# A change to a kernel

A Trainium2 kernel in Tile. Each change is traced through the code before it is run; then its result is given, and at the end why.

## The inputs

From the reference program:

~~~python
D_MODEL = 1024
BATCH = 1
SEQ = 512
DEPTH = 2
CHUNK = 64
Q_BLOCK = 128
N_A_LAYERS = DEPTH // 2
N_B_LAYERS = DEPTH - N_A_LAYERS
A_HEADS = 8
A_HEAD_DIM = D_MODEL // (2 * A_HEADS)
B_HEADS = 16
B_HEAD_DIM = D_MODEL // B_HEADS
LEFT_CHUNKS = 8
BAND_CHUNKS = LEFT_CHUNKS + 1
MAX_REL_DIST = 256
D_FF = -(-8 * D_MODEL // (3 * 256)) * 256
ROPE_THETA = 10000.0
LN_EPS = 1e-5
SUBLN_EPS = 1e-5
DEEPNORM_ALPHA = (2 * DEPTH) ** 0.25
DEEPNORM_BETA = (8 * DEPTH) ** -0.25
kernel_name = "yoco_diffattn_chunkband_deepnorm"
_drawn_inputs = setup_inputs
def setup_inputs(seed: int = 0) -> dict:
    key = jax.random.key(seed)
    ks = jax.random.split(key, 14)
    f32 = jnp.float32
    d = D_MODEL
    nrm = lambda k, shape, sc: jax.random.normal(k, shape, f32) * sc
    return {
        "x": nrm(ks[0], (BATCH, SEQ, d), 1.0),
        "a_w_qkv": nrm(ks[1], (N_A_LAYERS, d, 3 * d), d ** -0.5),
        "a_lambda": nrm(ks[2], (N_A_LAYERS, 4, A_HEAD_DIM), 0.1),
        "a_subln_g": 1.0 + nrm(ks[3], (N_A_LAYERS, 2 * A_HEAD_DIM), 0.02),
        "a_w_o": nrm(ks[4], (N_A_LAYERS, d, d), d ** -0.5 * DEEPNORM_BETA),
        "kv_w": nrm(ks[5], (d, 2 * d), d ** -0.5),
        "b_w_q": nrm(ks[6], (N_B_LAYERS, d, d), d ** -0.5),
        "b_rel_bias": nrm(ks[7], (N_B_LAYERS, B_HEADS, 2 * MAX_REL_DIST + 1), 0.2),
        "b_w_o": nrm(ks[8], (N_B_LAYERS, d, d), d ** -0.5 * DEEPNORM_BETA),
        "ln_g": 1.0 + nrm(ks[9], (DEPTH, 2, d), 0.02),
        "ln_b": nrm(ks[10], (DEPTH, 2, d), 0.02),
        "ffn_w_in": nrm(ks[11], (DEPTH, d, 2 * D_FF), d ** -0.5),
        "ffn_w_out": nrm(ks[12], (DEPTH, D_FF, d), D_FF ** -0.5 * DEEPNORM_BETA),
    }
def setup_inputs(seed=0):
    import zlib
    import numpy as np
    out = dict(_drawn_inputs(seed))
    spreads = {}
    factors = {'a_subln_g': 22.816, 'b_rel_bias': 7.216}
    for name, (base, spread) in spreads.items():
        noise = np.random.default_rng([zlib.crc32(name.encode()), seed]).standard_normal(out[name].shape)
        drawn = base * np.exp(spread * noise) if base else spread * noise
        out[name] = __import__('jax').numpy.asarray(drawn.astype(out[name].dtype))
    for name, factor in factors.items():
        out[name] = (out[name] * factor).astype(out[name].dtype)
    return out
~~~

## The kernel

This version passes the check below.

~~~python
import math
from contextlib import ExitStack
import numpy as np
import concourse.bass as bass
import concourse.tile as tile
from concourse import mybir
from concourse._compat import with_exitstack
from concourse.masks import make_identity
F32 = mybir.dt.float32
F32R = mybir.dt.float32r
BF16 = mybir.dt.bfloat16
AF = mybir.ActivationFunctionType
ALU = mybir.AluOpType
AX = mybir.AxisListType
P = 128
S = 512
D = 1024
NT = S // P
KT = D // P
HA = 8
HB = 16
DFF = 2816
NF = DFF // P
HALF = 512
ALPHA = 4 ** 0.25
LN_EPS = 1e-5
SUBLN_EPS = 1e-5
LAMBDA_INIT = 0.8 - 0.6 * math.exp(-0.3 * 0)
SCALE = 64 ** -0.5
NEG = -(2.0 ** 100)
EXT = 640
NRAW = 3
ET = mybir.EngineType
MANUAL = {ET.PE, ET.Activation, ET.DVE, ET.Pool, ET.SP}
NSPL = 4
AHEAD = 2
HELD = 6
FA = ((1000.0, 1500.0, 300.0), (700.0, 1200.0, 100.0), 26, (1000.0, 1800.0, 1500.0))
FB = ((1300.0, 1600.0, 1000.0), (1300.0, 1600.0, 1000.0), 26, (1300.0, 1600.0, 1000.0))
@with_exitstack
def trunk(ctx, tc, x, a_w_qkv, a_lambda, a_subln_g, a_w_o, kv_w, b_w_q, b_rel_bias, b_w_o,
          ln_g, ln_b, ffn_w_in, ffn_w_out, cos_t, sin_t, out):
    nc = tc.nc
    PS = bass.MemoryType.PSUM
    const = ctx.enter_context(tc.tile_pool(name="const", bufs=1))
    small = ctx.enter_context(tc.tile_pool(name="small", bufs=4))
    resid = ctx.enter_context(tc.tile_pool(name="resid", bufs=4))
    lnp = ctx.enter_context(tc.tile_pool(name="lnp", bufs=1))
    wraw = ctx.enter_context(tc.tile_pool(name="wraw", bufs=NRAW))
    wspl = ctx.enter_context(tc.tile_pool(name="wspl", bufs=NSPL))
    psp = ctx.enter_context(tc.tile_pool(name="psp", bufs=2, space=PS))
    dram = ctx.enter_context(tc.tile_pool(name="dram", bufs=1, space=bass.MemoryType.DRAM))
    def bank(tag, name):
        return psp.tile([P, HALF], F32, tag=tag, name=name)
    def pair(name):
        return psp.tile([P, 2, HALF], F32, tag="sc", name=name)
    clk = [0.0]
    pending = []
    def mm(out_, lhsT, rhs, start, stop, cost=1.0):
        nc.tensor.matmul(out_, lhsT, rhs, start=start, stop=stop)
        clk[0] += cost * (out_.free_size() / 2.4 + 3)
    def transpose(out_, in_):
        nc.tensor.transpose(out_, in_, ident)
        clk[0] += 109
    def later(ns, fn):
        pending.append((clk[0] + ns, len(pending), fn))
    def tick(everything=False):
        while pending:
            first_ = min(pending, key=lambda p_: p_[0])
            if first_[0] > clk[0] and not everything:
                break
            pending.remove(first_)
            first_[2]()
    def now(gen):
        for _ in gen:
            tick()
    def weave(main, fill):
        credit = 0.0
        def more():
            at = clk[0]
            if next(fill, None) is None:
                return None
            tick()
            return clk[0] - at
        for want in main:
            if callable(want):
                while not want():
                    credit += more()
                continue
            tick()
            credit -= want
            while credit < 0:
                got = more()
                if not got:
                    credit = 0.0
                    break
                credit += got
        now(fill)
    ident = const.tile([P, P], F32, name="ident")
    make_identity(nc, ident)
    mexp = const.tile([P, 1], F32, name="mexp")
    nc.gpsimd.memset(mexp, -0.5)
    ind = const.tile([1, P], BF16, name="ind")
    nc.vector.memset(ind[:, 0:64], 1.0)
    nc.vector.memset(ind[:, 64:P], 0.0)
    negrow = const.tile([1, 64], BF16, name="negrow")
    nc.vector.memset(negrow, NEG)
    xTh = const.tile([P, KT, S], F32R, name="xTh")
    xTl = const.tile([P, KT, S], F32R, name="xTl")
    plan, order = {}, []
    def chunk(key, w, k0, nk, c0, n, pool=False):
        order.append(key)
        plan[key] = (w.rearrange("(k p) n -> p k n", p=P)[:, k0:k0 + nk, c0:c0 + n], [nk, n], pool)
    def plan_cols(key, w, c0, pool=False):
        chunk(key, w, 0, KT, c0, P, pool)
    def plan_out(name, w, nk, held):
        for h in range(2):
            for c in range(nk // 2):
                chunk(f"{name}_{h}_{c}", w, 2 * c, 2, h * HALF, HALF, h == 1 and c >= (nk - held) // 2)
    def plan_ffn(l):
        for f in range(NF):
            plan_cols(f"g{l}_{f}", ffn_w_in[l], f * P, f < 2)
            plan_cols(f"u{l}_{f}", ffn_w_in[l], DFF + f * P, f < 2)
        plan_out(f"fo{l}", ffn_w_out[l], NF, HELD)
    def plan_values(name, w, c0, g, pool=False):
        for c in range(2):
            chunk(f"{name}_{g}_{c}", w, 4 * c, 4, c0 + g * 256, 256, pool)
    w_qkv = a_w_qkv[0]
    def plan_qk_a(h):
        plan_cols(f"q{h}", w_qkv, h * P)
        plan_cols(f"k{h}", w_qkv, D + h * P, h > 1)
    def plan_qk_b(p):
        plan_cols(f"bq{p}", b_w_q[0], p * P, p == 0)
        plan_cols(f"bk{p}", kv_w, p * P, p == 0)
    FILL_A = [("qk", 2), ("qk", 3), ("v", 2), ("qk", 4), ("qk", 5), ("v", 3), ("qk", 6), ("qk", 7)]
    FILL_B = [("qk", 2), ("qk", 3), ("v", 2), ("qk", 4), ("qk", 5), ("v", 3), ("qk", 6), ("qk", 7)]
    plan_values("va", w_qkv, 2 * D, 0)
    plan_qk_a(0)
    plan_values("va", w_qkv, 2 * D, 1)
    plan_qk_a(1)
    for kind, i in FILL_A:
        plan_qk_a(i) if kind == "qk" else plan_values("va", w_qkv, 2 * D, i, True)
    plan_out("oa", a_w_o[0], KT, KT)
    plan_ffn(0)
    plan_qk_b(0)
    plan_values("vb", kv_w, D, 0)
    plan_qk_b(1)
    plan_values("vb", kv_w, D, 1)
    for kind, i in FILL_B:
        plan_qk_b(i) if kind == "qk" else plan_values("vb", kv_w, D, i, True)
    plan_out("ob", b_w_o[0], KT, KT)
    plan_ffn(1)
    raws, splits = {}, {}
    state = {"raw": 0, "split": 0, "live": 0, "taken": 0}
    def fetch():
        i = state["raw"]
        if i < len(order):
            src, shape, _ = plan[order[i]]
            raws[i] = wraw.tile([P] + shape, F32, tag="raw", name=f"raw_{order[i]}")
            nc.sync.dma_start(raws[i], src)
            state["raw"] += 1
    def advance():
        while state["live"] < NSPL and state["split"] < min(len(order), state["taken"] + AHEAD):
            i = state["split"]
            key = order[i]
            _, shape, pool = plan[key]
            raw = raws.pop(i)
            hi = wspl.tile([P] + shape, F32R, tag="hi", name=f"hi_{key}")
            nc.scalar.copy(hi, raw)
            lo = wspl.tile([P] + shape, F32R, tag="lo", name=f"lo_{key}")
            (nc.gpsimd if pool else nc.vector).tensor_sub(lo, raw, hi.bitcast(F32))
            splits[key] = (hi, lo)
            state["split"] += 1
            state["live"] += 1
            fetch()
    def take(key):
        assert order[state["taken"]] == key, (order[state["taken"]], key)
        state["taken"] += 1
        advance()
        return splits[key]
    def free(key):
        del splits[key]
        state["live"] -= 1
        advance()
    def feature_major(ps, w, lo=0, hi=S):
        wh, wl = w
        n = 0
        for kt in range(KT):
            for w_, x_ in ((wh, xTh), (wh, xTl), (wl, xTh)):
                mm(ps, w_[:, kt, :], x_[:, kt, lo:hi], start=(n == 0), stop=(n == 3 * KT - 1))
                n += 1
            yield True
    def token_major(ps, sh, sl, wh, wl, first, last):
        for i, (s_, w_) in enumerate(((sh, wh), (sh, wl), (sl, wh))):
            mm(ps, s_, w_, start=(first and i == 0), stop=(last and i == 2))
    def transpose_split(src, t):
        for g in range(2):
            pt = bank("sm", f"xt_ps_{t}_{g}")
            for j in range(4):
                transpose(pt[:, j * P:(j + 1) * P], src[:, (4 * g + j) * P:(4 * g + j + 1) * P])
            pv = pt.rearrange("p (j q) -> p j q", j=4)
            dh = xTh[:, 4 * g:4 * g + 4, t * P:(t + 1) * P]
            dl = xTl[:, 4 * g:4 * g + 4, t * P:(t + 1) * P]
            nc.scalar.copy(dh, pv)
            nc.vector.tensor_sub(dl, pv, dh.bitcast(F32))
    def ln_params(l, i):
        g = lnp.tile([P, D], F32, tag="g", name=f"ln_g_{l}_{i}")
        b = lnp.tile([P, D], F32, tag="b", name=f"ln_b_{l}_{i}")
        nc.sync.dma_start(g, ln_g[l, i:i + 1, :].broadcast_to([P, D]))
        nc.sync.dma_start(b, ln_b[l, i:i + 1, :].broadcast_to([P, D]))
        return g, b
    def residual(y, ps, h, st):
        ys = y[:, h * HALF:(h + 1) * HALF]
        nc.vector.scalar_tensor_tensor(ys, ys, ALPHA, ps, op0=ALU.mult, op1=ALU.add)
        nc.vector.bn_stats(st[:, h, :], ys)
    def layer_norm(y, st, g, b, name, done_=None):
        mv = small.tile([P, 2], F32, tag="mv", name=f"mv_{name}")
        nc.vector.bn_aggr(mv, st)
        rs = small.tile([P, 1], F32, tag="rs", name=f"rs_{name}")
        nc.gpsimd.tensor_scalar_add(rs, mv[:, 1:2], LN_EPS)
        nc.gpsimd.tensor_tensor(rs, rs, mexp, op=ALU.pow)
        for h in range(2):
            sl = slice(h * HALF, (h + 1) * HALF)
            nc.vector.scalar_tensor_tensor(y[:, sl], y[:, sl], mv[:, 0:1], g[:, sl],
                                           op0=ALU.subtract, op1=ALU.mult)
        for h in range(2):
            sl = slice(h * HALF, (h + 1) * HALF)
            nc.vector.scalar_tensor_tensor(y[:, sl], y[:, sl], rs, b[:, sl], op0=ALU.mult, op1=ALU.add)
            if done_:
                done_(sl)
    def project_out(sth, stl, nk, get_xres, banks0, lead, held, gate, ln, tr, name):
        def step(b, t, k, w_, j):
            ts_ = slice(t * P, (t + 1) * P)
            token_major(b, sth(k)[:, ts_], stl(k)[:, ts_], w_[0][:, j, :], w_[1][:, j, :], k == 0, k == nk - 1)
            return True
        b01 = banks0(0)
        ws = []
        for c in range(lead // 2):
            while not gate(2 * c + 1):
                yield True
            ws.append(take(f"{name}_0_{c}"))
            for j in range(2):
                for t in range(2):
                    yield step(b01[t], t, 2 * c + j, ws[c], j)
        while not gate(-1):
            yield True
        b23 = banks0(1)
        for c in range(lead // 2):
            for j in range(2):
                for t in range(2):
                    yield step(b23[t], 2 + t, 2 * c + j, ws[c], j)
            free(f"{name}_0_{c}")
        xres = get_xres()
        for c in range(lead // 2, nk // 2):
            while not gate(2 * c + 1):
                yield True
            w_ = take(f"{name}_0_{c}")
            for j in range(2):
                for t in range(NT):
                    yield step((b01 + b23)[t], t, 2 * c + j, w_, j)
            free(f"{name}_0_{c}")
        sts = []
        for t in range(NT):
            sts.append(small.tile([P, 2, 6], F32, tag="st", name=f"st_{name}_{t}"))
        for t in (2, 3, 0, 1) if lead else range(NT):
            residual(xres[t], (b01 + b23)[t], 0, sts[t])
        pa, pb = pair(f"{name}_1a"), pair(f"{name}_1b")
        banks = [pa[:, 0, :], pa[:, 1, :], pb[:, 0, :], pb[:, 1, :]]
        split = (nk - held) // 2
        for c in range(split):
            w_ = take(f"{name}_1_{c}")
            for j in range(2):
                for t in range(NT):
                    yield step(banks[t], t, 2 * c + j, w_, j)
            free(f"{name}_1_{c}")
        ws = []
        for t in range(NT):
            for i in range(held // 2):
                if t == 0:
                    ws.append(take(f"{name}_1_{split + i}"))
                for j in range(2):
                    yield step(banks[t], t, 2 * (split + i) + j, ws[i], j)
                if t == NT - 1:
                    free(f"{name}_1_{split + i}")
            residual(xres[t], banks[t], 1, sts[t])
            ln(t, xres[t], sts[t])
            if tr and t in (1, 2):
                tr(t - 1, xres[t - 1])
    def swiglu(l, xres, pre, ln, tr):
        with tc.tile_pool(name=f"hp{l}", bufs=1, reuse_waits="tile") as hp, \
                tc.tile_pool(name=f"fp{l}", bufs=2, reuse_waits="tile") as fp:
            hs = [hp.tile([P, 2, S], F32R, name=f"h_{l}_{f}") for f in range(NF)]
            def gate_up(f, gu, w, lo, hi, last):
                n = hi - lo
                for i, nm in enumerate("gu"):
                    now(feature_major(gu[:, i, lo:hi], w[i], lo, hi))
                    if last:
                        free(f"{nm}{l}_{f}")
                sg = fp.tile([P, S], F32, tag="sg", name=f"sg_{l}_{f}_{lo}")
                nc.scalar.activation(sg[:, :n], gu[:, 0, lo:hi], AF.Silu)
                nc.vector.tensor_mul(sg[:, :n], sg[:, :n], gu[:, 1, lo:hi])
                h = hs[f]
                nc.scalar.copy(h[:, 0, lo:hi], sg[:, :n])
                nc.vector.tensor_sub(h[:, 1, lo:hi], sg[:, :n], h[:, 0, lo:hi].bitcast(F32))
            def weights(f):
                return take(f"g{l}_{f}"), take(f"u{l}_{f}")
            pre[0]()
            pairs = [(pair(f"gu_{l}_{f}"), weights(f)) for f in range(2)]
            for f in range(2):
                gate_up(f, *pairs[f], 0, S // 2, False)
            pre[1]()
            for f in range(2):
                gate_up(f, *pairs[f], S // 2, S, True)
            for f in range(2, NF):
                gate_up(f, pair(f"gu_{l}_{f}"), weights(f), 0, S, True)
            def banks0(i):
                return [bank(("sm", "pj")[i], f"f{l}_0_{i}{j}") for j in range(2)]
            now(project_out(lambda k: hs[k][:, 0, :], lambda k: hs[k][:, 1, :], NF, lambda: xres,
                            banks0, 0, HELD, lambda k: True, ln, tr, f"fo{l}"))
    values_done = [0]
    def value_quarter(g, banks, name):
        ws = [take(f"{name}_{g}_{c}") for c in range(2)]
        def part(i):
            for t in (2 * i, 2 * i + 1):
                b = banks[i][:, (t % 2) * 256:(t % 2) * 256 + 256]
                for k in range(KT):
                    ts_ = slice(t * P, (t + 1) * P)
                    w_ = ws[k // 4]
                    token_major(b, xTh[:, k, ts_], xTl[:, k, ts_], w_[0][:, k % 4, :], w_[1][:, k % 4, :],
                                k == 0, k == KT - 1)
                    if t == NT - 1 and k % 4 == 3:
                        free(f"{name}_{g}_{k // 4}")
                    yield True
                nc.scalar.copy(vt[t][:, g * 256:(g + 1) * 256], b)
            if i:
                values_done[0] = g + 1
        return part(0), part(1)
    def value_fill(g, name):
        banks = [bank("pj", f"{name}_ps{i}_{g}") for i in range(2)]
        for p_ in value_quarter(g, banks, name):
            yield from p_
    def scores(sc, q, k, qt):
        kend = (qt + 1) * P
        N = max(kend, 256)
        qs = slice(qt * P, (qt + 1) * P)
        for i, (a, b) in enumerate(((0, 0), (0, 1), (1, 0))):
            for m in range(2):
                ms = slice(m * 64, (m + 1) * 64)
                mm(sc[:, m, :N], q[a][ms, qs], k[b][ms, :N], start=(i == 0), stop=False)
        for m in range(2):
            mm(sc[:, m, kend - 64:kend], ind, negrow, start=False, stop=True)
    xin = []
    for t in range(NT):
        xt = resid.tile([P, D], F32, tag="res", name=f"xin_{t}")
        nc.sync.dma_start(xt, x[0, t * P:(t + 1) * P, :])
        xin.append(xt)
        if t < 2:
            fetch()
    while state["raw"] < NRAW:
        fetch()
    phase = ExitStack()
    oTp = phase.enter_context(tc.tile_pool(name="oTa", bufs=1))
    ap1 = phase.enter_context(tc.tile_pool(name="ap1", bufs=1))
    ap2 = phase.enter_context(tc.tile_pool(name="ap2", bufs=2))
    oTh = oTp.tile([P, KT, S], F32R, name="oTh")
    oTl = oTp.tile([P, KT, S], F32R, name="oTl")
    cosb = ap1.tile([P, S], F32, name="cosb")
    sinb = ap1.tile([P, S], F32, name="sinb")
    nc.sync.dma_start(cosb, cos_t)
    nc.sync.dma_start(sinb, sin_t)
    lam_in = ap1.tile([P, 4, 64], F32, name="lam_in")
    nc.sync.dma_start(lam_in.rearrange("p a b -> p (a b)"),
                      a_lambda.rearrange("o a b -> o (a b)").broadcast_to([P, 256]))
    gsub = ap1.tile([P, P], F32, name="gsub")
    nc.sync.dma_start(gsub, a_subln_g[0:1, :].broadcast_to([P, P]))
    qk = {}
    def qk_a(h):
        res = {}
        def rope(nm, scale, ps):
            r = ap2.tile([P, S], F32, tag="r", name=f"{nm}r_{h}")
            nc.scalar.copy(r, ps)
            sw = ap2.tile([P, S], F32, tag="sw", name=f"{nm}sw_{h}")
            for b in range(4):
                nc.sync.dma_start(sw[b * 32:(b + 1) * 32, :], r[(b ^ 1) * 32:((b ^ 1) + 1) * 32, :])
            rc = ap2.tile([P, S], F32, tag="rc", name=f"{nm}rc_{h}")
            nc.vector.tensor_mul(rc, r, cosb)
            def turn():
                nc.gpsimd.tensor_mul(sw, sw, sinb)
            def add():
                nc.vector.tensor_add(rc, rc, sw)
                hi = ap2.tile([P, S], F32R, tag=nm + "h", name=f"{nm}h_{h}")
                nc.scalar.activation(hi, rc, AF.Copy, scale=scale)
                res[nm + "h"] = hi
            def low():
                hi = res[nm + "h"]
                lo = ap2.tile([P, S], F32R, tag=nm + "l", name=f"{nm}l_{h}")
                nc.vector.scalar_tensor_tensor(lo, rc, scale, hi.bitcast(F32), op0=ALU.mult, op1=ALU.subtract)
                res[nm] = (hi, lo)
                if "q" in res and "k" in res:
                    qk[h] = (res["q"], res["k"])
            later(3500, turn)
            later(5200, add)
            later(6200, low)
        for nm, scale in (("q", SCALE), ("k", 1.0)):
            w = take(f"{nm}{h}")
            ps = bank("pj", f"{nm}_ps_{h}")
            yield from feature_major(ps, w)
            free(f"{nm}{h}")
            rope(nm, scale, ps)
    va, vb = pair("va_ps0"), pair("va_ps1")
    vbank = [va[:, 0, 0:256], va[:, 1, 0:256], vb[:, 0, 0:256], vb[:, 1, 0:256]]
    def first_values(t, c, w_):
        ts_ = slice(t * P, (t + 1) * P)
        for j in range(4):
            k = 4 * c + j
            token_major(vbank[t], xTh[:, k, ts_], xTl[:, k, ts_], w_[0][:, j, :], w_[1][:, j, :],
                        k == 0, k == KT - 1)
    transpose_split(xin[0], 0)
    w0 = take("va_0_0")
    transpose_split(xin[1], 1)
    first_values(0, 0, w0)
    first_values(1, 0, w0)
    w1 = take("va_0_1")
    transpose_split(xin[2], 2)
    first_values(0, 1, w1)
    first_values(1, 1, w1)
    transpose_split(xin[3], 3)
    for t in (2, 3):
        for c, w_ in ((0, w0), (1, w1)):
            first_values(t, c, w_)
    free("va_0_0")
    free("va_0_1")
    vt = []
    for t in range(NT):
        vt.append(resid.tile([P, D], F32, tag="res", name=f"va_{t}"))
    for t in range(NT):
        nc.scalar.copy(vt[t][:, 0:256], vbank[t])
    values_done[0] = 1
    now(qk_a(0))
    now(value_fill(1, "va"))
    lam_m = ap1.tile([P, 2, 64], F32, name="lam_m")
    nc.vector.tensor_mul(lam_m, lam_in[:, 0:4:2, :], lam_in[:, 1:4:2, :])
    lam_s = ap1.tile([P, 2], F32, name="lam_s")
    nc.vector.tensor_reduce(lam_s, lam_m, axis=AX.X, op=ALU.add)
    lam_e = ap1.tile([P, 2], F32, name="lam_e")
    nc.scalar.activation(lam_e, lam_s, AF.Exp)
    nlam = ap1.tile([P, 1], F32, name="nlam")
    nc.vector.tensor_sub(nlam, lam_e[:, 1:2], lam_e[:, 0:1])
    nc.vector.tensor_scalar_add(nlam, nlam, -LAMBDA_INIT)
    nc.vector.tensor_scalar_mul(gsub, gsub, 1.0 - LAMBDA_INIT)
    now(qk_a(1))
    def unit_a(h, qt):
        kend = (qt + 1) * P
        n_ = f"{h}_{qt}"
        q, k = qk[h]
        sc = pair(f"sc_{n_}")
        scores(sc, q, k, qt)
        nm = small.tile([P, 2], F32, tag="nm", name=f"nm_{n_}")
        nc.vector.tensor_reduce(nm, sc[:, :, :kend], axis=AX.X, op=ALU.max, negate=True)
        e = ap2.tile([P, 2, HALF], F32, tag="e", name=f"e_{n_}")
        s = small.tile([P, 2], F32, tag="s", name=f"s_{n_}")
        for m in range(2):
            nc.scalar.activation(e[:, m, :kend], sc[:, m, :kend], AF.Exp, bias=nm[:, m:m + 1],
                                 accum_out=s[:, m:m + 1])
        yield
        r = small.tile([P, 2], F32, tag="r", name=f"r_{n_}")
        nc.vector.reciprocal(r, s)
        c = small.tile([P, 1], F32, tag="c", name=f"c_{n_}")
        nc.vector.scalar_tensor_tensor(c, s[:, 0:1], r[:, 1:2], nlam, op0=ALU.mult, op1=ALU.mult)
        nc.vector.scalar_tensor_tensor(e[:, 0, :kend], e[:, 1, :kend], c, e[:, 0, :kend],
                                       op0=ALU.mult, op1=ALU.add)
        yield
        pt = bank("sm", f"at_{n_}")
        for kt in range(qt + 1):
            transpose(pt[:, kt * P:(kt + 1) * P], e[:, 0, kt * P:(kt + 1) * P])
        aT = ap2.tile([P, HALF], F32, tag="aT", name=f"aT_{n_}")
        nc.scalar.copy(aT[:, :kend], pt[:, :kend])
        yield
        for kt in range(qt + 1):
            mm(pt[:, 0:P], aT[:, kt * P:(kt + 1) * P], vt[kt][:, h * P:(h + 1) * P],
               start=(kt == 0), stop=(kt == qt), cost=4.0)
        sq = ap2.tile([P, P], F32, tag="sq", name=f"sq_{n_}")
        ms = small.tile([P, 1], F32, tag="ms", name=f"ms_{n_}")
        nc.scalar.activation(sq, pt[:, 0:P], AF.Square, scale=r[:, 0:1], accum_out=ms)
        nc.gpsimd.tensor_scalar(ms, ms, 1.0 / P, SUBLN_EPS, op0=ALU.mult, op1=ALU.add)
        rr = small.tile([P, 1], F32, tag="rr", name=f"rr_{n_}")
        nc.gpsimd.tensor_tensor(rr, ms, mexp, op=ALU.pow)
        nc.gpsimd.tensor_tensor(rr, rr, r[:, 0:1], op=ALU.mult)
        yield
        nc.vector.scalar_tensor_tensor(sq, pt[:, 0:P], rr, gsub, op0=ALU.mult, op1=ALU.mult)
        yield
        transpose(pt[:, P:2 * P], sq)
        oh = oTh[:, h, qt * P:(qt + 1) * P]
        nc.scalar.copy(oh, pt[:, P:2 * P])
        nc.vector.tensor_sub(oTl[:, h, qt * P:(qt + 1) * P], pt[:, P:2 * P], oh.bitcast(F32))
        yield
    done = {"o": -1, "s": False}
    def attention_a():
        units = [(h, qt) for h in range(HA) for qt in range(NT)]
        live = {}
        nu = len(units)
        for i in range(nu + 2):
            fs = FA[0] if i < FA[2] else FA[1] if i < nu else FA[3]
            if i < nu:
                h = units[i][0]
                yield lambda: h in qk and 2 * values_done[0] > h
                live[i] = unit_a(*units[i])
                next(live[i])
                done["s"] = i == nu - 1
                yield fs[0]
            if i >= 2:
                next(live[i - 2])
                next(live.pop(i - 2))
                done["o"] = units[i - 2][0] - (units[i - 2][1] < NT - 1)
            if 0 <= i - 1 < nu:
                next(live[i - 1])
                if i < nu:
                    next(live[i])
                yield fs[1]
                next(live[i - 1])
                yield fs[2]
            elif i < nu:
                next(live[i])
    def fill(lst, qkf, name, oproj):
        for kind, i in lst:
            yield from (qkf(i) if kind == "qk" else value_fill(i, name))
        yield from oproj
    def o_proj(oh, ol, res_src, l, name):
        def get_xres():
            del xres[:]
            for t in range(NT):
                xt = resid.tile([P, D], F32, tag="res", name=f"{name}_x_{t}")
                nc.sync.dma_start(xt, res_src(t))
                xres.append(xt)
            lng.append(ln_params(l, 0))
            return xres
        def banks0(i):
            if i == 0:
                return [bank("pj", f"{name}_0_{j}") for j in range(2)]
            pa = pair(f"{name}_0_23")
            return [pa[:, 0, :], pa[:, 1, :]]
        def gate(k):
            return done["s"] if k < 0 else done["o"] >= k
        yield from project_out(
            lambda k: oh[:, k, :], lambda k: ol[:, k, :], KT, get_xres, banks0, 6, 8, gate,
            lambda t, xr, st: layer_norm(xr, st, *lng[-1], f"{l}0_{t}"),
            lambda t, xr: transpose_split(xr, t), name)
    xres, lng = [], []
    extd = dram.tile([HB, EXT], F32, name="extd")
    skew = dram.tile([HB, P, EXT], F32, name="skew")
    tab = ap1.tile([HB, 513], F32, name="tab")
    nc.sync.dma_start(tab, b_rel_bias[0])
    nc.sync.dma_start(extd[:, 255:EXT], tab[:, 0:EXT - 255])
    lead = ap1.tile([HB, 255], F32, name="lead")
    nc.vector.tensor_copy(lead, tab[:, 0:1].broadcast_to([HB, 255]))
    nc.sync.dma_start(extd[:, 0:255], lead)
    weave(attention_a(), fill(FILL_A, qk_a, "va", o_proj(oTh, oTl, lambda t: x[0, t * P:(t + 1) * P, :], 0, "oa")))
    tick(True)
    phase.close()
    lng.append(ln_params(0, 1))
    x2d = dram.tile([S, D], F32, name="x2d")
    for h in range(HB):
        nc.gpsimd.dma_start(skew[h], extd[h:h + 1, :].broadcast_to([P, EXT]))
    def ln_01(t, xr, st):
        layer_norm(xr, st, *lng[-1], f"01_{t}")
        nc.sync.dma_start(x2d[t * P:(t + 1) * P, :], xr)
    def pre(xr):
        return [lambda: transpose_split(xr[2], 2), lambda: transpose_split(xr[3], 3)]
    swiglu(0, xres, pre(xres), ln_01, lambda t, xr: transpose_split(xr, t))
    phase = ExitStack()
    oTp = phase.enter_context(tc.tile_pool(name="oTb", bufs=1, reuse_waits="tile"))
    bp1 = phase.enter_context(tc.tile_pool(name="bp1", bufs=1, reuse_waits="tile"))
    bp2 = phase.enter_context(tc.tile_pool(name="bp2", bufs=2, reuse_waits="tile"))
    oTh = oTp.tile([P, KT, S], F32R, name="oTh1")
    oTl = oTp.tile([P, KT, S], F32R, name="oTl1")
    def qk_b(p):
        parts = [("bq", SCALE), ("bk", 1.0)]
        res = []
        def split_(nm, scale, ps):
            hi = bp2.tile([P, S], F32R, tag=nm + "h", name=f"{nm}h_{p}")
            lo = bp2.tile([P, S], F32R, tag=nm + "l", name=f"{nm}l_{p}")
            nc.scalar.activation(hi, ps, AF.Copy, scale=scale)
            nc.vector.scalar_tensor_tensor(lo, ps, scale, hi.bitcast(F32), op0=ALU.mult, op1=ALU.subtract)
            res.append((hi, lo))
        if p == 0:
            ws = [take(f"{nm}{p}") for nm, _ in parts]
            pss = [bank("pj", f"{nm}_ps_{p}") for nm, _ in parts]
            for lo in (0, S // 2):
                for w, ps, (nm, _) in zip(ws, pss, parts):
                    now(feature_major(ps[:, lo:lo + S // 2], w, lo, lo + S // 2))
                    if lo:
                        free(f"{nm}{p}")
                yield True
            for (nm, scale), ps in zip(parts, pss):
                split_(nm, scale, ps)
        else:
            for nm, scale in parts:
                w = take(f"{nm}{p}")
                ps = bank("pj", f"{nm}_ps_{p}")
                yield from feature_major(ps, w)
                free(f"{nm}{p}")
                split_(nm, scale, ps)
        qk[p] = res
    qk = {}
    pre_b = pre(xres)
    pre_b[0]()
    first = qk_b(0)
    next(first)
    va = pair("vb_ps_0")
    values_done[0] = 0
    v0 = value_quarter(0, [va[:, 0, :], va[:, 1, :]], "vb")
    pre_b[1]()
    vt = []
    for t in range(NT):
        vt.append(resid.tile([P, D], F32, tag="res", name=f"vb_{t}"))
    now(v0[0])
    now(first)
    now(v0[1])
    now(qk_b(1))
    now(value_fill(1, "vb"))
    KOFF = 384
    PW = 3 * KOFF + HALF
    held = {}
    def prepare_b(p):
        vs = bp1.tile([P, NT, 2, 2, 64], F32R, tag="vs", name=f"vs_{p}")
        for kt in range(NT):
            vv = vt[kt][:, p * P:(p + 1) * P].rearrange("p (h e) -> p h e", h=2)
            nc.scalar.copy(vs[:, kt, :, 0, :], vv)
            nc.gpsimd.tensor_sub(vs[:, kt, :, 1, :], vv, vs[:, kt, :, 0, :].bitcast(F32))
        pth, ptl = [], []
        for m in range(2):
            ph = bp1.tile([P, PW], F32R, tag=f"pth{m}", name=f"pth_{2 * p + m}")
            pl = bp1.tile([P, PW], F32R, tag=f"ptl{m}", name=f"ptl_{2 * p + m}")
            for z in (ph, pl):
                nc.gpsimd.memset(z[:, 3 * KOFF + 256:3 * KOFF + 384].bitcast(F32), 0.0)
            pth.append(ph)
            ptl.append(pl)
        held[p] = (vs, pth, ptl)
    def load_bias(p):
        bias = []
        for m in range(2):
            h = 2 * p + m
            bt = bp1.tile([P, HALF], F32, tag=f"bias{m}", name=f"bias_{h}")
            nc.sync.dma_start(bt, bass.AP(tensor=skew.tensor, offset=skew.offset + h * P * EXT + P - 1,
                                          ap=[[EXT - 1, P], [1, HALF]]))
            bias.append(bt)
        biases[p] = bias
    biases = {}
    def unit_b(p, qt):
        q, k = qk[p]
        bias = biases[p]
        kend = (qt + 1) * P
        n_ = f"b{p}_{qt}"
        sc = pair(f"sc_{n_}")
        scores(sc, q, k, qt)
        e = bp2.tile([P, 2, HALF], F32, tag="e", name=f"e_{n_}")
        mx = small.tile([P, 2], F32, tag="nm", name=f"mx_{n_}")
        s = small.tile([P, 2], F32, tag="s", name=f"s_{n_}")
        for m in range(2):
            nc.vector.tensor_tensor_reduce(
                out=e[:, m, :kend], in0=sc[:, m, :kend], in1=bias[m][:, HALF - kend:HALF],
                scale=1.0, scalar=-3.0e38, op0=ALU.add, op1=ALU.max, accum_out=mx[:, m:m + 1])
        nc.vector.tensor_scalar_mul(mx, mx, -1.0)
        for m in range(2):
            nc.scalar.activation(e[:, m, :kend], e[:, m, :kend], AF.Exp, bias=mx[:, m:m + 1],
                                 accum_out=s[:, m:m + 1])
        yield
        r = small.tile([P, 2], F32, tag="r", name=f"r_{n_}")
        nc.vector.reciprocal(r, s)
        for m in range(2):
            nc.vector.tensor_scalar_mul(e[:, m, :kend], e[:, m, :kend], r[:, m:m + 1])
        yield
        _, pth, ptl = held[p]
        for m in range(2):
            pt = bank("sm", f"pt_{n_}_{m}")
            for kt in range(qt + 1):
                transpose(pt[:, kt * P:(kt + 1) * P], e[:, m, kt * P:(kt + 1) * P])
            dh = pth[m][:, qt * P:qt * P + P]
            dl = ptl[m][:, qt * P:qt * P + P]
            pv = pt[:, 0:P]
            if qt:
                ap = [[KOFF, qt + 1], [1, P]]
                dh = bass.AP(tensor=dh.tensor, offset=dh.offset, ap=[dh.ap[0]] + ap)
                dl = bass.AP(tensor=dl.tensor, offset=dl.offset, ap=[dl.ap[0]] + ap)
                pv = pt.rearrange("p (k q) -> p k q", k=NT)[:, 0:qt + 1, :]
            nc.scalar.copy(dh, pv)
            nc.vector.tensor_sub(dl, pv, dh.bitcast(F32))
        yield
    def values_b(p):
        vs, pth, ptl = held.pop(p)
        ot = bp2.tile([P, S], F32, tag="ot", name=f"ot_{p}")
        for m in range(2):
            po = bank("sm", f"po_{p}_{m}")
            for kt, lo in ((0, 0), (1, 128), (2, 256), (3, 256)):
                for i, src in enumerate((pth[m], ptl[m])):
                    mm(po[:, lo:S], vs[:, kt, m, :, :].rearrange("p a e -> p (a e)"),
                       src[:, kt * KOFF + lo:kt * KOFF + S],
                       start=(kt == 0 and i == 0), stop=(kt == NT - 1 and i == 1))
            tl = bp2.tile([64, S], F32, tag="tl", name=f"tl_{p}_{m}")
            nc.scalar.copy(tl, po[64:P, :])
            nc.vector.tensor_add(ot[m * 64:(m + 1) * 64, :], po[0:64, :], tl)
        nc.scalar.copy(oTh[:, p, :], ot)
        nc.vector.tensor_sub(oTl[:, p, :], ot, oTh[:, p, :].bitcast(F32))
    def attention_b():
        units = [(p, qt) for p in range(HB // 2) for qt in range(NT)]
        live = {}
        nu = len(units)
        load_bias(0)
        for i in range(nu + 2):
            fs = FB[0] if i < FB[2] else FB[1] if i < nu else FB[3]
            if i < nu:
                p, qt = units[i]
                yield lambda: p in qk and 2 * values_done[0] > p
                live[i] = unit_b(p, qt)
                next(live[i])
                done["s"] = i == nu - 1
                yield fs[0]
            if i >= 2 and units[i - 2][1] == NT - 1:
                values_b(units[i - 2][0])
                done["o"] = units[i - 2][0]
                yield fs[1]
            if i < nu:
                next(live[i])
                if qt == 1 or i == 0:
                    prepare_b(p) if p not in held else None
                if qt == NT - 1 and p + 1 < HB // 2:
                    load_bias(p + 1)
            if 0 <= i - 1 < nu:
                next(live.pop(i - 1))
                yield fs[2]
    done["o"], done["s"] = -1, False
    weave(attention_b(), fill(FILL_B, qk_b, "vb", o_proj(oTh, oTl, lambda t: x2d[t * P:(t + 1) * P, :], 1, "ob")))
    tick(True)
    phase.close()
    lng.append(ln_params(1, 1))
    def ln_11(t, xr, st):
        layer_norm(xr, st, *lng[-1], f"11_{t}",
                   lambda sl: nc.sync.dma_start(out[0, t * P:(t + 1) * P, sl], xr[:, sl]))
    swiglu(1, xres, pre(xres), ln_11, None)
def _rope():
    inv = (10000.0 ** (-np.arange(0, 64, 2, dtype=np.float64) / 64)).astype(np.float32)
    ang = np.arange(S, dtype=np.float32)[None, :] * inv[:, None]
    cos = np.cos(ang.astype(np.float64)).astype(np.float32)
    sin = np.sin(ang.astype(np.float64)).astype(np.float32)
    return (np.ascontiguousarray(np.concatenate([cos, cos, cos, cos], 0)),
            np.ascontiguousarray(np.concatenate([-sin, sin, -sin, sin], 0)))
_INS = ['x', 'a_w_qkv', 'a_lambda', 'a_subln_g', 'a_w_o', 'kv_w', 'b_w_q', 'b_rel_bias', 'b_w_o',
        'ln_g', 'ln_b', 'ffn_w_in', 'ffn_w_out']
_OUTS = [((1, S, D), 'float32')]
def kernel(**inputs):
    import concourse.bacc as _bacc
    from concourse.bass_utils import run_bass_kernel_spmd as _run
    nc = _bacc.Bacc("TRN2", target_bir_lowering=False, num_devices=1)
    cos, sin = _rope()
    named = [(n, np.ascontiguousarray(inputs[n])) for n in _INS] + [("cos", cos), ("sin", sin)]
    arrays, args = {}, []
    for name, a in named:
        arrays[f"in_{name}_dram"] = a
        args.append(nc.dram_tensor(f"in_{name}_dram", a.shape, mybir.dt.from_np(a.dtype), kind="ExternalInput").ap())
    for i, (shape, dtype) in enumerate(_OUTS):
        dt = mybir.dt.from_np(np.dtype(dtype))
        args.append(nc.dram_tensor(f"out_{i}_dram", shape, dt, kind="ExternalOutput").ap())
    with tile.TileContext(nc) as tc:
        with tc.manual_schedule(engines=MANUAL):
            trunk(tc, *args)
    r = _run(nc, [arrays], core_ids=[0])
    got = tuple(r.results[0][f"out_{i}_dram"] for i in range(len(_OUTS)))
    return got[0]
~~~

## The check

Each version is built for the chip and then run in the instruction-level simulator with its race detector on. The run must end, and the outputs must be finite and agree with the reference within bounds. A version can fail by a data race, a semaphore race, a deadlock, NaN or inf, wrong values, a read of memory that it has not written, or a refusal by the build. The simulator fills memory that was never written with NaN and refuses most reads of bytes that still belong to an earlier tile. Tile gives a tile its slot at its first write; tiles of one tag take their slots in the order in which the code first writes them, while other ready work may be reordered; a deadlock over slots is found when the kernel is built.

## Change 1, to the kernel above

~~~diff
--- before.py
+++ after.py
@@ -35,8 +35,8 @@
 NSPL = 4
 AHEAD = 2
 HELD = 6
-FA = ((1000.0, 1500.0, 300.0), (700.0, 1200.0, 100.0), 26, (1000.0, 1800.0, 1500.0))
-FB = ((1300.0, 1600.0, 1000.0), (1300.0, 1600.0, 1000.0), 26, (1300.0, 1600.0, 1000.0))
+FA = ((1000.0, 1200.0, 700.0), (600.0, 600.0, 400.0), 26, (600.0, 1300.0, 1300.0))
+FB = ((1300.0, 1200.0, 300.0), (800.0, 800.0, 200.0), 26, (2000.0, 1600.0, 1000.0))
 @with_exitstack
 def trunk(ctx, tc, x, a_w_qkv, a_lambda, a_subln_g, a_w_o, kv_w, b_w_q, b_rel_bias, b_w_o,
           ln_g, ln_b, ffn_w_in, ffn_w_out, cos_t, sin_t, out):
@@ -312,6 +312,8 @@
             for f in range(2):
                 gate_up(f, *pairs[f], S // 2, S, True)
             for f in range(2, NF):
+                if l == 0 and f - 2 < HB:
+                    nc.sync.dma_start(skew[f - 2], extd[f - 2:f - 1, :].broadcast_to([P, EXT]))
                 gate_up(f, pair(f"gu_{l}_{f}"), weights(f), 0, S, True)
             def banks0(i):
                 return [bank(("sm", "pj")[i], f"f{l}_0_{i}{j}") for j in range(2)]
@@ -331,7 +333,8 @@
                     if t == NT - 1 and k % 4 == 3:
                         free(f"{name}_{g}_{k // 4}")
                     yield True
-                nc.scalar.copy(vt[t][:, g * 256:(g + 1) * 256], b)
+            for t in (2 * i, 2 * i + 1):
+                nc.scalar.copy(vt[t][:, g * 256:(g + 1) * 256], banks[i][:, (t % 2) * 256:(t % 2) * 256 + 256])
             if i:
                 values_done[0] = g + 1
         return part(0), part(1)
@@ -374,6 +377,7 @@
     gsub = ap1.tile([P, P], F32, name="gsub")
     nc.sync.dma_start(gsub, a_subln_g[0:1, :].broadcast_to([P, P]))
     qk = {}
+    done = {"o": -1, "s": False, "n": 0}
     def qk_a(h):
         res = {}
         def rope(nm, scale, ps):
@@ -387,6 +391,9 @@
             def turn():
                 nc.gpsimd.tensor_mul(sw, sw, sinb)
             def add():
+                if done["n"] < 4 * (h - 1):
+                    return later(300, add)
+                later(1000, low)
                 nc.vector.tensor_add(rc, rc, sw)
                 hi = ap2.tile([P, S], F32R, tag=nm + "h", name=f"{nm}h_{h}")
                 nc.scalar.activation(hi, rc, AF.Copy, scale=scale)
@@ -400,13 +407,18 @@
                     qk[h] = (res["q"], res["k"])
             later(3500, turn)
             later(5200, add)
-            later(6200, low)
         for nm, scale in (("q", SCALE), ("k", 1.0)):
             w = take(f"{nm}{h}")
             ps = bank("pj", f"{nm}_ps_{h}")
             yield from feature_major(ps, w)
             free(f"{nm}{h}")
             rope(nm, scale, ps)
+    extd = dram.tile([HB, EXT], F32, name="extd")
+    skew = dram.tile([HB, P, EXT], F32, name="skew")
+    tab = ap1.tile([HB, 513], F32, name="tab")
+    nc.sync.dma_start(tab, b_rel_bias[0])
+    nc.sync.dma_start(extd[:, 255:EXT], tab[:, 0:EXT - 255])
+    lead = ap1.tile([HB, 255], F32, name="lead")
     va, vb = pair("va_ps0"), pair("va_ps1")
     vbank = [va[:, 0, 0:256], va[:, 1, 0:256], vb[:, 0, 0:256], vb[:, 1, 0:256]]
     def first_values(t, c, w_):
@@ -438,6 +450,8 @@
     values_done[0] = 1
     now(qk_a(0))
     now(value_fill(1, "va"))
+    nc.vector.tensor_copy(lead, tab[:, 0:1].broadcast_to([HB, 255]))
+    nc.sync.dma_start(extd[:, 0:255], lead)
     lam_m = ap1.tile([P, 2, 64], F32, name="lam_m")
     nc.vector.tensor_mul(lam_m, lam_in[:, 0:4:2, :], lam_in[:, 1:4:2, :])
     lam_s = ap1.tile([P, 2], F32, name="lam_s")
@@ -476,6 +490,7 @@
         aT = ap2.tile([P, HALF], F32, tag="aT", name=f"aT_{n_}")
         nc.scalar.copy(aT[:, :kend], pt[:, :kend])
         yield
+        pt = bank("sm", f"o_{n_}")
         for kt in range(qt + 1):
             mm(pt[:, 0:P], aT[:, kt * P:(kt + 1) * P], vt[kt][:, h * P:(h + 1) * P],
                start=(kt == 0), stop=(kt == qt), cost=4.0)
@@ -489,17 +504,17 @@
         yield
         nc.vector.scalar_tensor_tensor(sq, pt[:, 0:P], rr, gsub, op0=ALU.mult, op1=ALU.mult)
         yield
-        transpose(pt[:, P:2 * P], sq)
+        pt = bank("sm", f"ot_{n_}")
+        transpose(pt[:, 0:P], sq)
         oh = oTh[:, h, qt * P:(qt + 1) * P]
-        nc.scalar.copy(oh, pt[:, P:2 * P])
-        nc.vector.tensor_sub(oTl[:, h, qt * P:(qt + 1) * P], pt[:, P:2 * P], oh.bitcast(F32))
-        yield
-    done = {"o": -1, "s": False}
+        nc.scalar.copy(oh, pt[:, 0:P])
+        nc.vector.tensor_sub(oTl[:, h, qt * P:(qt + 1) * P], pt[:, 0:P], oh.bitcast(F32))
+        yield
     def attention_a():
         units = [(h, qt) for h in range(HA) for qt in range(NT)]
         live = {}
         nu = len(units)
-        for i in range(nu + 2):
+        for i in range(nu + 3):
             fs = FA[0] if i < FA[2] else FA[1] if i < nu else FA[3]
             if i < nu:
                 h = units[i][0]
@@ -507,20 +522,21 @@
                 live[i] = unit_a(*units[i])
                 next(live[i])
                 done["s"] = i == nu - 1
-                yield fs[0]
-            if i >= 2:
+                done["n"] = i + 1
+            yield fs[0]
+            if i >= 3:
+                next(live.pop(i - 3))
+                done["o"] = units[i - 3][0] - (units[i - 3][1] < NT - 1)
+            if 0 <= i - 2 < nu:
                 next(live[i - 2])
-                next(live.pop(i - 2))
-                done["o"] = units[i - 2][0] - (units[i - 2][1] < NT - 1)
+            if i < nu:
+                next(live[i])
+            yield fs[1]
+            if 0 <= i - 2 < nu:
+                next(live[i - 2])
             if 0 <= i - 1 < nu:
                 next(live[i - 1])
-                if i < nu:
-                    next(live[i])
-                yield fs[1]
-                next(live[i - 1])
-                yield fs[2]
-            elif i < nu:
-                next(live[i])
+            yield fs[2]
     def fill(lst, qkf, name, oproj):
         for kind, i in lst:
             yield from (qkf(i) if kind == "qk" else value_fill(i, name))
@@ -546,21 +562,11 @@
             lambda t, xr, st: layer_norm(xr, st, *lng[-1], f"{l}0_{t}"),
             lambda t, xr: transpose_split(xr, t), name)
     xres, lng = [], []
-    extd = dram.tile([HB, EXT], F32, name="extd")
-    skew = dram.tile([HB, P, EXT], F32, name="skew")
-    tab = ap1.tile([HB, 513], F32, name="tab")
-    nc.sync.dma_start(tab, b_rel_bias[0])
-    nc.sync.dma_start(extd[:, 255:EXT], tab[:, 0:EXT - 255])
-    lead = ap1.tile([HB, 255], F32, name="lead")
-    nc.vector.tensor_copy(lead, tab[:, 0:1].broadcast_to([HB, 255]))
-    nc.sync.dma_start(extd[:, 0:255], lead)
     weave(attention_a(), fill(FILL_A, qk_a, "va", o_proj(oTh, oTl, lambda t: x[0, t * P:(t + 1) * P, :], 0, "oa")))
     tick(True)
     phase.close()
     lng.append(ln_params(0, 1))
     x2d = dram.tile([S, D], F32, name="x2d")
-    for h in range(HB):
-        nc.gpsimd.dma_start(skew[h], extd[h:h + 1, :].broadcast_to([P, EXT]))
     def ln_01(t, xr, st):
         layer_norm(xr, st, *lng[-1], f"01_{t}")
         nc.sync.dma_start(x2d[t * P:(t + 1) * P, :], xr)
@@ -599,9 +605,12 @@
                 ps = bank("pj", f"{nm}_ps_{p}")
                 yield from feature_major(ps, w)
                 free(f"{nm}{p}")
+                while done["n"] < 4 * (p - 1):
+                    yield True
                 split_(nm, scale, ps)
         qk[p] = res
     qk = {}
+    done.update(o=-1, s=False, n=0)
     pre_b = pre(xres)
     pre_b[0]()
     first = qk_b(0)
@@ -714,21 +723,21 @@
                 live[i] = unit_b(p, qt)
                 next(live[i])
                 done["s"] = i == nu - 1
-                yield fs[0]
+                done["n"] = i + 1
+            yield fs[0]
             if i >= 2 and units[i - 2][1] == NT - 1:
                 values_b(units[i - 2][0])
                 done["o"] = units[i - 2][0]
-                yield fs[1]
             if i < nu:
                 next(live[i])
-                if qt == 1 or i == 0:
-                    prepare_b(p) if p not in held else None
+                if (qt == 1 or i == 0) and p not in held:
+                    prepare_b(p)
                 if qt == NT - 1 and p + 1 < HB // 2:
                     load_bias(p + 1)
+            yield fs[1]
             if 0 <= i - 1 < nu:
                 next(live.pop(i - 1))
-                yield fs[2]
-    done["o"], done["s"] = -1, False
+            yield fs[2]
     weave(attention_b(), fill(FILL_B, qk_b, "vb", o_proj(oTh, oTl, lambda t: x2d[t * P:(t + 1) * P, :], 1, "ob")))
     tick(True)
     phase.close()
~~~

### Trace

1. Hunks in order.
 - FA/FB: fill budgets, in build-time ns, used by `weave`.
 - `swiglu`: 16 skew copies on `nc.sync` for l == 0, f = 2..17.
 - `value_quarter`: ACT copies moved after both t of a bank.
 - `done` moved up, with "n" added.
 - `qk_a`: `add` is deferred until `done["n"] >= 4*(h-1)`; `low` is queued by `add`.
 - extd, skew, tab and lead are created earlier; lead is written after `value_fill(1, "va")`.
 - `unit_a`: new "sm" tiles `o_` and `ot_`.
 - `attention_a`: three-deep pipeline.
 - Old extd block and gpsimd skew loop removed.
 - `qk_b`: gate before `split_`; `done.update`.
 - `attention_b`: yields moved.

2. Skew copies. f runs 2..21 and `f - 2 < HB` admits 0..15, so all 16 rows are written. `extd` and `skew` are trunk locals, assigned before `swiglu(0, ...)` runs. Source and destination are both F32 [128, 640] in DRAM with no cast, and the source repeats elements while the destination does not. The Trainium skill's DMA page allows a repeated source, and plain copies may be issued from SP. The same page warns that a queue does not order a read after a write. The extd writes, the skew copies and the later `load_bias` reads are all accesses to DRAM tiles whose waits are generated from their access history. Each skew row is named once, before `load_bias(0)`. Closed.

3. extd contents. `tab` is DMA-written, columns 255:640 take tab[:, 0:385], and columns 0:255 take lead. `lead` is written by DVE before its DMA. Both tiles sit in ap1, which stays open until `phase.close()`, and the total space is unchanged.

4. `value_quarter`. Bank i holds t = 2i in columns 0..255 and t = 2i+1 in 256..511. Could the second t's start flag spoil the first, now that it is not yet copied? The skill's PSUM page says first_mm clears bits over the bank, not data, and the first group has already finished. Both halves survive until the copies. `values_done` is set after the copies of part(1).

5. Unit segments. Unit j at i=j gets scores and combine; at i=j+1 transposes to aT; at i=j+2 the value matmuls, and after fs[1] the DVE scaling; at i=j+3 the final transpose. That is six `next` calls for six yields. For the last unit, 31: at i=32 aT, at i=33 values and scaling, at i=34 pop. range(35) ends at 34. No StopIteration.

6. "sm" slots, two banks. The order inside trip i is ot_{i-3}, o_{i-2}, at_{i-1}. ot_{i-3} takes the slot of o_{i-3}, whose Square and scaling were issued in trip i-1. o_{i-2} takes at_{i-2}'s, read by the aT copy in trip i-1. at_{i-1} takes ot_{i-3}'s, read earlier in the same trip. Each new tile reads only 0:P, which it wrote. Could `transpose_split` from the fill intrude? It needs gate(7), reached only when unit 31 is popped. Closed.

7. Rotating SBUF tags. e_j is last read in trip j+1, before e_{j+2}. aT_j is read in trip j+2 before aT_{j+1} is written. sq_j is read in trip j+3 before sq_{j+1}. r_j lives until trip j+2, with four bufs. All fit.

8. Gate on `add`. qh has two slots; q_h reuses q_{h-2}, read by the scores of units up to 4(h-1)-1. n >= 4(h-1) says exactly that those were issued. h=2 wants n=4, h=7 wants 24. `tick(True)` at the end sees n=32, so no endless requeue.

9. Does a deferred `add` hold rc and sw (two bufs each) past the next head's rope? One q or k costs 24*216.3 = 5.19 us and a value quarter 10.5 us. A trip requests 2.9 us of fill. q3 finishes at about i=5.4, and q2's gate opened at i=3. q3's gate opens at i=7, and q4 finishes at about i=12.6. q4's gate is i=11, with q5 at 16.2. q6 at 23.4 is past gate n=20. At i=24 a forced wait runs k6 to F=73.0 and about 6.5 us more, so q7 ends 5.2 us after k6; q6's `low` is well before that. No inversion.

10. Can `while not want()` spin without advancing clk? At i=28 head 7 is wanted; F is about 79.5 and k7 ends at 83.4. After k7 only the o_proj lead steps remain, until gate(-1) stalls. These are 3 chunks * 2 * 2 = 12 steps of 649 ns. `add` is due at 5200: step 8 gives 5192, step 9 gives 5841. `low` is then due at 6841; step 11 gives 7139. Eleven of twelve suffice. Gate(5) needs done["o"] >= 5: unit 24 = (6,0), popped at i=27, gives 6-1 = 5. n = 28 >= 24. The loop ends with one step to spare.

11. Does `get_xres` claim vt's slots before unit 31 reads vt at i=33? The forced wait leaves about 11.9 us of credit. Trips 28..31 use 6.4, trip 32 uses 3.2 and 0.6 falls before the values at i=33: 10.2 in all. The second lead needs another 7.8 us, so `get_xres` comes after the attention generator ends. Closed. b23 takes an sc pair only after done["s"], when all score tiles have their readers issued.

12. `qk_b` gate. While closed it yields without clk moving; a numeric want then breaks on `not got`. A callable want at unit 4p sees n = 4p >= 4(p-1), and the earlier heads' gates are lower, so the fill moves. p=0 has no gate and p=1 tests n < 0. `done.update` precedes every use in the second half. Value quarters 2 and 3 sit behind gates 8 and 16, open at i=16 and i=24.

13. `attention_b`. Unit segments are unchanged. At i=4p+5 `values_b(p)` comes first, then `prepare_b(p+1)`, then unit (p+1, 0)'s transposes, so the single-buffered vs and pth are read before being replaced. Trips 32 and 33 guard `live` by i < nu and i-1 < nu.

14. Forecast. No fault was found. The riskiest new part is the deferred `add`/`low` at head 7, where the build could spin; twelve lead steps against eleven needed close it. The next risk is the new `sm` tiles, closed by every reader of the older tile being issued earlier. The version is expected to pass.

Verdict before the run: it passes the check (chance of passing: 86 in 100).

### Result

The version passed the check.

## Why change 1 passed

A near version deadlocked:

~~~text
DeadlockException: Deadlock detected!
Tile raw_bq4_6016 (needed by I-6017, InstDMACopy from kernel.py::160) is waiting for a slot of tag 'raw' of pool 'wraw' (bufs=3); all of that tag's slots are held by raw_bk3_5806, raw_vb_2_0_5812, raw_vb_2_1_5939.
Tile bqh_2_6008 (needed by I-6010, InstActivation from kernel.py::585) is waiting for a slot of tag 'bqh' of pool 'bp2' (bufs=2); all of that tag's slots are held by bqh_0_5672, bqh_1_5761.
Tile pt_b0_1_0_6063 (needed by I-6064, InstMatmult from kernel.py::63) is waiting for a slot of tag 'sm' of pool 'psp' (bufs=2); all of that tag's slots are held by pt_b0_0_0_6022, pt_b0_0_1_6026.
[cut]
~~~

From that version to this one:

~~~diff
--- before.py
+++ after.py
@@ -378,4 +378,5 @@
     nc.sync.dma_start(gsub, a_subln_g[0:1, :].broadcast_to([P, P]))
     qk = {}
+    done = {"o": -1, "s": False, "n": 0}
     def qk_a(h):
         res = {}
@@ -391,4 +392,7 @@
                 nc.gpsimd.tensor_mul(sw, sw, sinb)
             def add():
+                if done["n"] < 4 * (h - 1):
+                    return later(300, add)
+                later(1000, low)
                 nc.vector.tensor_add(rc, rc, sw)
                 hi = ap2.tile([P, S], F32R, tag=nm + "h", name=f"{nm}h_{h}")
@@ -404,5 +408,4 @@
             later(3500, turn)
             later(5200, add)
-            later(6200, low)
         for nm, scale in (("q", SCALE), ("k", 1.0)):
             w = take(f"{nm}{h}")
@@ -508,5 +511,4 @@
         nc.vector.tensor_sub(oTl[:, h, qt * P:(qt + 1) * P], pt[:, 0:P], oh.bitcast(F32))
         yield
-    done = {"o": -1, "s": False}
     def attention_a():
         units = [(h, qt) for h in range(HA) for qt in range(NT)]
@@ -521,4 +523,5 @@
                 next(live[i])
                 done["s"] = i == nu - 1
+                done["n"] = i + 1
             yield fs[0]
             if i >= 3:
@@ -603,7 +606,10 @@
                 yield from feature_major(ps, w)
                 free(f"{nm}{p}")
+                while done["n"] < 4 * (p - 1):
+                    yield True
                 split_(nm, scale, ps)
         qk[p] = res
     qk = {}
+    done.update(o=-1, s=False, n=0)
     pre_b = pre(xres)
     pre_b[0]()
@@ -718,4 +724,5 @@
                 next(live[i])
                 done["s"] = i == nu - 1
+                done["n"] = i + 1
             yield fs[0]
             if i >= 2 and units[i - 2][1] == NT - 1:
@@ -732,5 +739,4 @@
                 next(live.pop(i - 1))
             yield fs[2]
-    done["o"], done["s"] = -1, False
     weave(attention_b(), fill(FILL_B, qk_b, "vb", o_proj(oTh, oTl, lambda t: x2d[t * P:(t + 1) * P, :], 1, "ob")))
     tick(True)
~~~

The weakest place is `qk_b(2)`. Tag `bqh` has two slots, held by heads 0 and 1. Head 0's slot frees only after the scores of unit (0, 3).

In the near version no gate stood before `split_`. Fill runs 2.8 us a trip and `bq2` costs 5.19 us, so it ended in trip 1, when only two units had their scores traced. I-6010, the ACT write of `bqh_2`, was placed ahead of the copies of `pt_b0_0_0` and `pt_b0_0_1`. With ACT in manual order those copies likely sit behind it. They hold both `sm` slots, so `pt_b0_1_0` cannot start. On PE it precedes the scores of unit (0, 3), the last reader of `bqh_0`. That closes the cycle; the full `raw` tag is likely a consequence.

`while done["n"] < 4 * (p - 1)` makes p = 2 wait for n = 4, set at i = 3 after those scores. The deciding rule, from the message and the code, is that under a manual order a write reusing a slot must follow, in traced order, the old tile's last reader if that reader waits on work behind the write.

`add` gets the same rule for `qh` and `kh`. It must also not spin. At i = 28, `low` for k7 needs 11 lead steps of 649 ns and 12 exist.

The trace in hindsight. Step 8 states the deciding rule, for part A. Step 12 proves only that the `qk_b` gate opens, never naming the `bqh` reuse it protects, where the near version failed.

Step 9, "about 6.5 us more", is false. From k6's end, `add` is due at 5200 and runs at 9 × 649 = 5841. `low` is due at 6841 and runs at 11 × 649 = 7139, so 7.1 us. Step 10, "F is about 79.5", is therefore false: 72.97 + 7.14 = 80.1. Neither changes the end, as k7 still finishes at 83.4 and step 11's credit stays 11.9.

The pass settles the spin doubt in step 10 and the `sm` rotation in step 6 for this build. It says nothing about the chip.

To carry over. When fill work is interleaved with attention under a manual order, check that each write reusing a two-slot tag is traced after the last reader of the tile two back. Check too that a gate added for this on deferred work such as `add` opens before the fill stops advancing the build clock.
